# A change to a kernel

A Trainium2 kernel in raw Bass. Each change is traced through the code before it is run; then its result is given, and at the end why.

## The inputs

From the reference program:

~~~python
D_MODEL = 1024
BATCH = 1
SEQ = 256
DEPTH = 1
N_META = 16
MIX_WIDTH = D_MODEL
POOL_WIDTH = MIX_WIDTH // 2
POOL_WINDOWS = (2, 4, 8, 16)
N_POOL_GROUPS = 4
POOL_GROUP = POOL_WIDTH // N_POOL_GROUPS
GLA_HEADS = 4
GLA_VDIM = MIX_WIDTH - POOL_WIDTH
GLA_HEAD_V = GLA_VDIM // GLA_HEADS
GLA_KDIM = GLA_VDIM // 2
GLA_HEAD_K = GLA_KDIM // GLA_HEADS
GATE_RANK = 16
GATE_NORMALIZER = 16.0
CHUNK = 64
N_GROUPS = 4
EXPERTS_PER_GROUP = 4
N_EXPERTS = N_GROUPS * EXPERTS_PER_GROUP
TOP_K_IN_GROUP = 2
EXPERT_HIDDEN = D_MODEL // 4
EPS = 1e-6
IN_COLS = POOL_WIDTH + 2 * GLA_KDIM + 2 * GLA_VDIM + GATE_RANK
SPLIT_POINTS = (POOL_WIDTH,
                POOL_WIDTH + GLA_KDIM,
                POOL_WIDTH + 2 * GLA_KDIM,
                POOL_WIDTH + 2 * GLA_KDIM + GLA_VDIM,
                POOL_WIDTH + 2 * GLA_KDIM + 2 * GLA_VDIM)
DEPTH_2 = 2
GRID_W = 64
CTX_LEN = 256
HEAD_DIM = 64
MIX_WIDTH_2 = D_MODEL
A_HEADS = 6
A_KV = 2
A_WINDOW = 128
A_BLOCK = 128
def setup_inputs(seed=0):
    out = dict(first_inputs(seed))
    for name, value in second_inputs(seed + 1).items():
        if name != "x":
            out[name + "_2"] = value
    return out
def setup_inputs(seed=0):
    import zlib
    import numpy as np
    out = dict(_drawn_inputs(seed))
    spreads = {}
    factors = {'b_router_group': 6.407,
     'b_router_expert': 8.0,
     'b_ada_2': 2.781,
     'norm_ffn1_2': 8.0,
     'norm_mix_2': 8.0,
     'q_norm_glob_2': 8.0,
     'k_norm_glob_2': 8.0,
     'sink_win_2': 8.0,
     'rpb_nbr_2': 8.0,
     'norm_ffn2_2': 8.0,
     'norm_final_2': 2.821}
    for name, (base, spread) in spreads.items():
        noise = np.random.default_rng([zlib.crc32(name.encode()), seed]).standard_normal(out[name].shape)
        drawn = base * np.exp(spread * noise) if base else spread * noise
        out[name] = __import__('jax').numpy.asarray(drawn.astype(out[name].dtype))
    for name, factor in factors.items():
        out[name] = (out[name] * factor).astype(out[name].dtype)
    return out
~~~

## The kernel

This version passes the check below. Parts that the changes do not touch are left out, as marked.

~~~python
from contextlib import ExitStack
import numpy as np
import concourse.bass as bass
from concourse import mybir
ALU = mybir.AluOpType
ACT = mybir.ActivationFunctionType
F32 = mybir.dt.float32
F32R = mybir.dt.float32r
AX_X = mybir.AxisListType.X
P = 128
D = 1024
KD = D // P
N_META, SEQ, CTX = 16, 256, 256
# ... lines 14 to 19 left out
N_GROUPS, PER_GROUP = 4, 4
N_EXPERTS = N_GROUPS * PER_GROUP
HID = D // 4
TILES = N_GROUPS + 1
STEPS = TILES * PER_GROUP
# ... lines 25 to 27 left out
FFN_F = 2816 // P
# ... lines 29 to 41 left out
UNIT = 16 * P
ADA_COLS = 512
# ... lines 44 to 49 left out
VEC_ROWS = sum(n for _, n in VEC.values())
# ... lines 51 to 83 left out
    before = (p[:, None] < p[None, :]) / D
# ... lines 85 to 94 left out
        self.sem, self.base = sem, base
# ... lines 96 to 100 left out
def program(nc, a, out):
    with ExitStack() as ctx:
# ... lines 103 to 111 left out
        def need(eng, sig, n=None):
            v = sig.at(n)
            if isinstance(v, int) and v <= 0:
                return
            eng.wait_ge(sig.sem, v)
# ... lines 117 to 127 left out
        h2 = sb("h2", [P, KD, T2])
        ada_w = sb("ada_w", [P, 2, 2, ADA_COLS])
# ... lines 130 to 134 left out
        vec = sb("vec", [P, VEC_ROWS])
        b_ada = sb("b_ada", [P, 144, 2])
        mod = sb("mod", [P, 144, 2])
        sc_c = sb("sc_c", [P, KD, 2])
# ... lines 139 to 153 left out
        ps = ctx.enter_context(nc.psum_tensor("ps", [P, 8, 512], F32))
# ... lines 155 to 226 left out
        for l in range(2):
            layers.append(dict(
                f1a=streamed("f1a", FFN_F, FFN_F, UNIT), f1b=streamed("f1b", 16, 8, 11 * P),
                q=streamed("q", 4, 4, UNIT), kv=streamed("kv", 5, 5, UNIT), out=streamed("out", 4, 4, UNIT),
                f2a=streamed("f2a", FFN_F, FFN_F, UNIT), f2b=streamed("f2b", 16, 8, 11 * P)))
# ... lines 232 to 238 left out
        def steps_of(v):
            return (2 * v, 2 * v + 1) if v < PER_GROUP else (v + PER_GROUP,)
# ... lines 241 to 270 left out
        ada_mac = signal("ada_mac", 0)
        ada_turned = signal("ada_turned", 0)
# ... lines 273 to 315 left out
        y_ready = [signal("y_ready", 8)]
# ... lines 317 to 323 stand in the diff
            "y_high", "y_low", "place_turned", "place_rows", "row_sums", "fin_means")}
# ... lines 325 to 330 left out
        for l in range(2):
            n = len(score_units(l))
            pairs = 16 if l == 0 else 8
            attn.append(dict(
                units=score_units(l), pairs=pairs, pre_sq=signal("at_pre_sq", 3), pre_pe=signal("at_pre_pe", 15),
# ... lines 336 to 386 left out
        Y_BANKS = (2, 6, 2, 2, 2)
# ... lines 388 to 397 left out
        CTX_ROWS = ((0, 3), (3, 7), (7, 8), (8, 8))
        def plain(k, T):
            return (tmp_a if k % 4 < 2 else tmp_b)[:, k % 2, 0:T]
# ... lines 401 to 409 stand in the diff
            first, count, share = ADA_LINEAR[ada]
            per = 4 // share
            c = i // share
            work = [(first + c, per * (i % share) + q) for q in range(per)] if c < count else []
            return work, first + c - 1 if i % share == 0 and 1 <= c <= count else None
        def ada_at(ada, n):
# ... lines 416 to 422 stand in the diff
                return min(4 * chunks, max(n - start, 0) * quarters // units)
            work = [(first + q // 4, q % 4) for q in range(until(n), until(n + 1))]
            done = until(n - 1) // 4
            return work, first + done - 1 if done > until(n - 2) // 4 else None
        def ada_tail(ada, n):
# ... lines 428 to 430 left out
        def _(sp):
            def rows(dst, src, s):
# ... lines 433 to 436 left out
            def unit(u, parts):
                before = raw_prior[u]
                if before is not None:
                    sp.wait_ge(hi_done.sem, before + 1)
                    sp.wait_ge(lo_done.sem, before + 1)
                for n, (dst, src) in enumerate(parts(eighths(u) if M0 <= u < M1 else raw[:, raw_of[u], :])):
                    sp.dma_start(dst, src).then_inc(ld_first if u == M0 and n < 2 else raw_full[raw_of[u]], 16)
            def linear(stg, w, col0=0, units=None, order=None):
                wv = w.rearrange("(k p) n -> p k n", p=P)
                for i in range(stg["units"]) if units is None else units:
                    def parts(r, i=i):
                        v = r.rearrange("p (k n) -> p k n", k=KD)
                        c = col0 + 2 * P * (order[i] if order else i)
                        return [(v[:, 0:4, :], wv[:, 0:4, c:c + 2 * P]), (v[:, 4:8, :], wv[:, 4:8, c:c + 2 * P])]
                    unit(stg["u0"] + i, parts)
# ... lines 452 to 465 left out
            def down(stg, w, kt2):
                wv = w.rearrange("(k p) n -> p k n", p=P)
                half = (kt2 + 1) // 2
                def body(i):
                    for j in range(4):
                        u = stg["u0"] + 4 * i + j
                        def parts(r, j=j):
                            v = r.rearrange("p (k n) -> p k n", n=P)
                            k0 = kt2 * (j % 2)
# ... lines 475 to 556 left out
        def _(act):
# ... lines 558 to 580 left out
            def ada_load(l, j, quarter):
                if isinstance(j, int):
                    l = j // ADA_CHUNKS
                slot = quarter % 2
                q = 4 * j + quarter
                if quarter == 1:
                    need(act, ada_folded, j)
                else:
                    need(act, ada_mac, 4 * (q - 1))
                k = 2 * quarter
                wv = a["w_ada_2"][l].rearrange("(k p) n -> p k n", p=P)
                c = bass.ds((j - ADA_CHUNKS * l) * ADA_COLS, ADA_COLS)
                act.dma_start(ada_w[:, slot, :, :], wv[:, k:k + 2, c]).then_inc(ada_full[slot], 16)
# ... lines 594 to 599 left out
            def linear(stg, squares=None, ada=None, behind=None, keep_last=0):
                for i in range(stg["units"]):
                    for c, quarter in ada_of_unit(ada, i)[0]:
                        ada_load(0, c, quarter)
                    if squares and i:
                        act.wait_ge(acc_free.sem, acc_free.at(stg["g0"] + i))
                        for k in (2 * i - 2, 2 * i - 1):
                            square(squares[0], k, k % 2, *squares[1:])
                    if squares and squares[0] in CLOSING and i == 2:
                        nc.scalar.activation(root_one[:, :], one, ACT.Sqrt)
                    if i < stg["units"] - keep_last:
                        split_hi(stg["u0"] + i + 2)
                    if behind:
                        behind(i)
# ... lines 614 to 649 left out
            def halves_norm(nm, l, m, after, convert, second=True):
                n, H, F = norm_of[nm], HALVES[nm], WHOLE[nm]
                t0 = 72 * l + 8 * m
                def squares(q):
# ... lines 654 to 739 left out
            def pooled_high(g0, bank):
                act.wait_ge(ev["pooled_sum"], g0 // 2 + 1)
                sc0 = VEC["pool_scale"][0]
                for g in (g0, g0 + 1):
                    nc.scalar.activation(yp_hi[:, g, :], ps[:, bank, SEQ * (g - g0):SEQ * (g - g0) + SEQ], ACT.Identity,
                                         scale=vec[:, sc0 + g:sc0 + g + 1]).then_inc(ev["pooled_hi"], 1)
            def beside_in1(i):
# ... lines 747 to 765 left out
                if i == 4:
                    for n in range(4):
# ... lines 768 to 801 stand in the diff
                c0 = 512 * (j // 4)
                nc.scalar.copy(ut[:, j // 2 % 2, c0:c0 + 512], ps[:, j % 4, :]).then_inc(ev["u_rows"], 1)
            act.wait_ge(ev["g_shift"], 1)
            nc.scalar.activation(r4b[:, :, :], r4a[:, :, :], ACT.Exp).then_inc(ev["g_exp"], 1)
# ... lines 806 to 812 left out
            def hidden_high(i):
                act.wait_ge(ev["hid_turned"], i + 1)
                nc.scalar.copy(ht_hi[:, i % 2, :, :], ps[:, 5, HID * (i % 2):HID * (i % 2) + HID].rearrange("p (k t) -> p k t", k=2)
                               ).then_inc(ev["ht_high"], 1)
            def tile_high(t):
                act.wait_ge(unit_done.sem, down_unit(max(4 * t - 1, 3)) + 1)
                for half in range(2):
# ... lines 820 to 836 stand in the diff
                for i in steps_of(v):
                    if i == steps_of(v)[-1]:
                        act.wait_ge(unit_done.sem, u + 2)
# ... lines 840 to 847 stand in the diff
                    nc.scalar.activation(root_one[:, :], one, ACT.Sqrt)
                split_hi(u + 4)
                if v == VISITS - 1:
                    hidden_high(STEPS - 1)
# ... lines 852 to 856 left out
                if v in (4, 5):
                    if v == 5:
                        act.wait_ge(ev["ctx_half"], 1)
                    for k in range(4 * (v - 4), 4 * (v - 4) + 4):
                        nc.scalar.activation(square_row(k), h2[:, k, SEQ:T2], ACT.Square).then_inc(ev["ctx_sq"], 1)
# ... lines 862 to 897 left out
            for l in range(2):
                L, A = layers[l], attn[l]
                last = l == 1
                TQ = SEQ if last else T2
# ... lines 902 to 907 left out
                def context_rows(i):
                    k0, k1 = CTX_ROWS[i]
# ... lines 910 to 947 left out
                def exps(i):
                    j, t = A["units"][i]
                    b, x, nq = score_banks(l, i), i % 3, len(queries_of(t))
                    act.wait_ge(A["logits"].sem, A["logits"].at(i + 1))
# ... lines 952 to 964 left out
                def yhi(i):
                    p = pair_index(l, i)
                    act.wait_ge(A["o"].sem, A["o"].at(p + 1))
                    nc.scalar.copy(u_hi[:, A["units"][i][0], y_cols(l, i)], ps[:, 6 + p % 2, 0:256]).then_inc(A["yhi"].sem, 1)
                for i in range(N + 5):
# ... lines 970 to 974 left out
                        exps(i)
# ... lines 976 to 982 stand in the diff
                         keep=() if last else (14, 15))
            n = norm_of["end2"]
            act.wait_ge(acc_free.sem, acc_free.at(end_of(layers[1]["f2b"])))
            square("end2", KD - 1, 1, h2, SEQ)
# ... lines 987 to 996 left out
        def _(dve):
# ... lines 998 to 1002 left out
            tt, ts, stt = nc.vector.tensor_tensor, nc.vector.tensor_scalar, nc.vector.scalar_tensor_tensor
            def split_lo(u):
                if u >= N_UNITS:
                    return
                low, full, high = w_view(w_lo, u_lo, u), raw_view(u), w_view(w_hi, u_hi, u)
                if u == M0:
                    dve.wait_ge(ev["first_high"], 1)
                    tt(low[:, 0:4, :], full[:, 0:4, :], high[:, 0:4, :].bitcast(F32), ALU.subtract).then_inc(ev["first_low"], 1)
                    dve.wait_ge(hi_done.sem, u + 1)
                    tt(low[:, 4:KD, :], full[:, 4:KD, :], high[:, 4:KD, :].bitcast(F32), ALU.subtract).then_inc(lo_done.sem, 1)
                    return
                dve.wait_ge(hi_done.sem, u + 1)
                tt(low, full, high.bitcast(F32), ALU.subtract).then_inc(lo_done.sem, 1)
# ... lines 1016 to 1038 stand in the diff
                dve.wait_ge(ada_mac.sem, 16 * j + 16)
                nc.vector.transpose(turned_acc, ada_acc[:, 0:r, :].rearrange("p v n -> p (v n)")).then_inc(ada_turned.sem, 1)
                dve.wait_ge(ada_turned.sem, j + 1)
                need(dve, ada_sum, j)
                nc.vector.reduce_sum(ada_red[:, 0:16 * r], turned_acc.rearrange("p (b i) -> p b i", i=32), AX_X
                                     ).then_inc(ada_folded.sem, 1)
            def ada_out(j):
                dve.wait_ge(ada_sum.sem, j + 1)
                nj = ADA_COLS // P
                v = bass.ds(nj * j, nj)
                r = len(ada_rows(j))
                for b in range(4):
                    q = slice(32 * b, 32 * b + 32)
                    sums = ps[q, 4, 0:16 * r].rearrange("p (v t b) -> p t v b", v=r, b=4)[:, :, :, b]
                    ins = tt(mod[q, v, 0:r], sums, b_ada[q, v, 0:r], ALU.add)
                ins.then_inc(mod_done.sem, 1)
# ... lines 1055 to 1118 left out
            def halves_norm(nm, l, m, nw, after, add_half, convert, second=True):
# ... lines 1120 to 1131 left out
                for k in range(KD):
# ... lines 1133 to 1135 left out
                    if k == 1 and not whole:
                        dve.wait_ge(unit_done.sem, after["u0"] + after["units"])
# ... lines 1138 to 1146 left out
            def ffn_up(stg, sig, T, n_units, ada, before_third=None):
                for n in range(n_units):
# ... lines 1149 to 1151 left out
                    work, complete = ada_at(ada, n)
# ... lines 1153 to 1158 left out
                    for c, quarter in work:
                        ada_quarter(c, quarter)
                complete = ada_tail(ada, n_units)
                if complete is not None:
                    ada_out(complete)
# ... lines 1164 to 1183 stand in the diff
                    c0, c1, v = HALVES[nm][q]
                    return stt(out=h2[:, KD - 1, c0:c1], in0=ps[:, 2 * (g % 2) + q, 0:c1 - c0], scalar=gate[:, KD - 1, v:v + 1],
                               in1=h2[:, KD - 1, c0:c1], op0=ALU.mult, op1=ALU.add)
# ... lines 1187 to 1197 left out
            def add_gated(T):
                def add(m, acc):
                    for v in range(T // SEQ):
                        c0 = SEQ * v
                        g = gate[:, m, v:v + 1] if isinstance(m, int) else gate[:, bass.ds(m, 1), v:v + 1].rearrange("p o t -> p (o t)")
                        ins = stt(out=row(h2, m, c0, c0 + SEQ), in0=acc[:, c0:c0 + SEQ], scalar=g,
                                  in1=row(h2, m, c0, c0 + SEQ), op0=ALU.mult, op1=ALU.add)
                    return ins
                return add
            def linear(stg, take, ada=None, tail=None, behind=None, keep_last=0, units=None):
                for i in range(stg["units"] if units is None else units):
# ... lines 1209 to 1226 stand in the diff
            nc.vector.tensor_copy(h1[:, :, 0:N_META], ps[:, 1, 0:128].rearrange("p (k t) -> p k t", k=KD)
# ... lines 1228 to 1233 left out
            nc.vector.tensor_copy(vec[:, :], ps[:, 0, 0:VEC_ROWS]).then_inc(rows_out.sem, 1)
# ... lines 1235 to 1243 left out
            tt(fin_eps[:, :], vec[:, fin:fin + KD], vec[:, fin:fin + KD], ALU.mult).then_inc(ev["fin_sq"], 1)
# ... lines 1245 to 1247 left out
            tt(glr_lo[:, :, :], glr_raw[:, :, :], glr_hi[:, :, :].bitcast(F32), ALU.subtract).then_inc(ev["low_split"], 1)
# ... lines 1249 to 1305 left out
            def chunk_state(n):
# ... lines 1307 to 1324 left out
            def chunk_out(n):
                dve.wait_ge(ev["o_sum"], n)
                c0, L = CHUNKS[n]
                nc.vector.tensor_copy(oT[:, :, c0:c0 + L], ps[:, 5, 0:256].rearrange("p (h c) -> p h c", h=4)
                                      ).then_inc(ev["o_out"], 1)
# ... lines 1330 to 1336 left out
            for i in range(8):
# ... lines 1338 to 1356 left out
                if i == 5:
                    chunk_state(0)
                    chunk_scores(1)
                    long_windows(0)
                if i == 6:
                    chunk_out(1)
# ... lines 1363 to 1371 stand in the diff
                    chunk_state(3)
            chunk_out(4)
            dve.wait_ge(ev["silu_r"], 1)
            gw = VEC["gla_norm"][0]
# ... lines 1376 to 1384 stand in the diff
                dve.wait_ge(ev["o_spread"], j + 1)
                tt(oT[:, 2 * j:2 * j + 2, N_META:T1], proj1[:, 12 + 2 * j:14 + 2 * j, N_META:T1],
                   ps[:, 6 + j, :].rearrange("p (h t) -> p h t", h=2), ALU.mult).then_inc(ev["gla_out"], 1)
            for j in range(2):
# ... lines 1389 to 1404 stand in the diff
            nc.vector.tensor_copy(lgT[:, :], ps[0:20, 6, 0:SEQ]).then_inc(ev["logits_out"], 1)
            dve.wait_ge(ev["logits_turned"], 1)
# ... lines 1407 to 1423 left out
            tt(r4a[:, :, :], lg[:, :, 0:4], spread(r1a[:, :]), ALU.subtract).then_inc(ev["g_shift"], 1)
# ... lines 1425 to 1429 left out
            tt(at4[:, :, :], at4[:, :, :], spread(r1b[:, :]), ALU.subtract).then_inc(ev["e_shift"], 1)
# ... lines 1431 to 1482 left out
            def modulation(l, nw, m):
# ... lines 1484 to 1486 left out
                for v in range(1 if l == 1 and m == 6 else 2):
                    ins = stt(out=coef[:, :, v], in0=mod[:, t0 + 8:t0 + 16, v], scalar=1.0, in1=vec[:, w0:w0 + 8],
                              op0=ALU.add, op1=ALU.mult)
                link(ins)
            def gates(l, m, by):
                t0 = 72 * l + 8 * m + 16
                need(dve, mod_done, {0: 6, 3: 12, 6: 18}[m] + ADA_CHUNKS * l)
                r = 1 if l == 1 and m >= 3 else 2
                link(ts(gate[:, :, 0:r], mod[:, t0:t0 + 8, 0:r], by, None, ALU.mult))
            def hidden_low(i):
                dve.wait_ge(ev["ht_high"], i + 1)
                tt(ht_lo[:, i % 2, :, :], ps[:, 5, HID * (i % 2):HID * (i % 2) + HID].rearrange("p (k t) -> p k t", k=2),
                   ht_hi[:, i % 2, :, :].bitcast(F32), ALU.subtract).then_inc(ev["ht_low"], 1)
            def tile_rest(t):
                for half in range(2):
                    dve.wait_ge(ev["y_high"], 2 * t + half + 1)
                    tt(tile_out(t, 1)[:, 4 * half:4 * half + 4, :], ps[:, Y_BANKS[t] + half, :].rearrange("p (d t) -> p d t", d=4),
                       tile_out(t, 0)[:, 4 * half:4 * half + 4, :].bitcast(F32), ALU.subtract).then_inc(ev["y_low"], 1)
            def gated(i):
                t, e = tile_of(i), (i // 2 if i < 2 * PER_GROUP else i) % PER_GROUP
                dve.wait_ge(ev["m_silu"], i + 1)
                stt(out=hid[:, i % 2, :], in0=gated_up[:, i % 2, :], scalar=share[:, t, e:e + 1],
                    in1=ps[:, i % 2, HID:2 * HID], op0=ALU.mult, op1=ALU.mult).then_inc(ev["m_hid"], 1)
# ... lines 1510 to 1515 left out
            for v in range(VISITS):
                work, complete = ada_at("moe", v)
                pair, u = len(steps_of(v)) > 1, gate_unit(v)
# ... lines 1519 to 1527 stand in the diff
                        for k in range(*CONTEXT_ROWS[v - 1]):
                            low_row("l0a", 0, 0, k)
                for i in steps_of(v):
# ... lines 1531 to 1545 stand in the diff
                if v in (4, 8, 12):
                    for t in (0, 1) if v == 4 else (v // 4,):
# ... lines 1548 to 1589 left out
            for l in range(2):
                L, A = layers[l], attn[l]
                last = l == 1
                TQ = SEQ if last else T2
                if last:
                    before = layers[0]["f2b"]
# ... lines 1596 to 1603 left out
                def context_rows(i):
                    k0, k1 = CTX_ROWS[i]
# ... lines 1606 to 1634 left out
                def logits(i):
# ... lines 1636 to 1649 left out
                        tt(by_head(shifted), by_head(low), sk, ALU.add).then_inc(A["logits"].sem, 1)
                    else:
                        ts(low, top, -1.0, None, ALU.mult).then_inc(A["logits"].sem, 1)
# ... lines 1653 to 1666 left out
                def ylo(i):
# ... lines 1668 to 1670 left out
                    tt(u_lo[:, j, y_cols(l, i)], ps[:, 6 + p % 2, 0:256], u_hi[:, j, y_cols(l, i)].bitcast(F32),
                       ALU.subtract).then_inc(A["ylo"].sem, 1)
# ... lines 1673 to 1684 left out
                def add_h2(i, acc):
                    for t in range(2):
                        for v in range(TQ // SEQ):
                            m, c0 = 2 * i + t, SEQ * v
# ... lines 1689 to 1695 stand in the diff
                ffn_down(L["f2b"], add_gated(TQ), None if last else "f2b", keep=0 if last else 2)
            n = norm_of["end2"]
# ... lines 1698 to 1705 left out
        def _(pool):
# ... lines 1707 to 1712 left out
            def ffn_up(sig, T, n_units, hi, lo, behind=None):
                for n in range(n_units):
                    pool.wait_ge(sig["hi"].sem, sig["hi"].at(n + 1))
                    tt(lo[:, n, 0:T], tmp_b[:, n % 2, 0:T], hi[:, n, 0:T].bitcast(F32), ALU.subtract).then_inc(sig["lo"].sem, 1)
# ... lines 1717 to 1748 left out
            for l in range(2):
                TQ = SEQ if l == 1 else T2
# ... lines 1751 to 1768 left out
        def _(pe):
            mm = nc.tensor.matmul
            def turn(dst, src, n):
                return nc.tensor.transpose(dst, src, ident[0:n, 0:n])
# ... lines 1773 to 1786 left out
            def mean_square(nm, k, slot, T, start, stop):
                n = norm_of[nm]
                pe.wait_ge(n["sq"].sem, n["sq"].at(k + 1))
                mm(ps[:, 5, 0:T], ones_d, tmp_b[:, slot, 0:T], start=start, stop=stop).then_inc(n["ms"].sem, 1)
# ... lines 1791 to 1804 left out
            def spread_factor(nm, q, bank, slot):
                n = norm_of[nm]
                pe.wait_ge(n["rstd"].sem, n["rstd"].at(q + 1))
                for t in range(2):
                    ins = mm(ps[:, bank, P * t:P * t + P], tok_inv[:, slot, t:t + 1].to_broadcast([P, P]), ident[:, :],
                             start=True, stop=True)
                ins.then_inc(n["spread"].sem, 1)
# ... lines 1812 to 1821 stand in the diff
                        pe.wait_ge(ready.sem, ready.at(k + 1))
                        for t in range(2):
                            ins = products(ps[:, 2 * g + t, 0:T], slot, [cols(t, k)], rows_of(u_hi, u_lo, k, 1, T, c0), T,
# ... lines 1825 to 1867 left out
            def close_linear(stg, nm, i):
                u, g = stg["u0"] + i, stg["g0"] + i
                begin(u, g)
                for q, (c0, c1, v) in enumerate(HALVES[nm]):
                    w = c1 - c0
                    rows = [(u_hi[:, k, c0:c1], u_lo[:, k, c0:c1]) for k in range(KD)]
                    for t in range(2):
                        acc = ps[:, 2 * (g % 2) + q, w * t:w * t + w]
# ... lines 1876 to 1884 left out
            def close_down(stg, nm, hi, lo, kt2):
# ... lines 1886 to 1888 left out
                for q, (c0, c1, v) in enumerate(HALVES[nm]):
                    acc = ps[:, 2 * (g % 2) + q, 0:c1 - c0]
                    rows = [(hi[:, k, c0:c1], lo[:, k, c0:c1]) for k in range(2 * kt2)]
# ... lines 1892 to 1904 left out
            def linear(stg, T, ready=None, squares=None, ada=None, tail=None, behind=None, i0=0, c0=0, opening=None, units=None):
                for i in range(i0, stg["units"] if units is None else units):
                    u, g = stg["u0"] + i, stg["g0"] + i
                    if opening and T == T2:
                        if i == 0:
                            open_two(opening, u, g, linear_cols)
                        if i < 2:
                            continue
                    begin(u, g)
                    if opening and i == 0:
                        open_halves(opening, u, g % 2, linear_cols, 1,
                                    {1: lambda: half_mean_squares(opening, 1), 7: lambda: spread_factor(opening, 1, 6, 1)})
                    else:
                        two_tiles(u, g % 2, lambda t, k: 2 * P * k + P * t, T, ready if i == 0 else None, c0)
                    if i == 0 and tail is not None:
                        ada_sums(tail)
                    complete = ada_of_unit(ada, i)[1]
                    if complete is not None:
                        ada_sums(complete)
                    if behind:
                        behind(i)
# ... lines 1926 to 1931 left out
            def ffn_up(stg, T, n_units, ada, opening=None, halves=2, whole=False, n0=0, before_third=None):
# ... lines 1933 to 1946 left out
                complete = ada_tail(ada, n_units)
# ... lines 1948 to 2239 left out
            def up_part(i, k, v, last):
# ... lines 2241 to 2243 left out
                acc = wide(i % 2)
                high, low = two_eighths(u, w_hi, u_hi, j), two_eighths(u, w_lo, u_lo, j)
                mm(acc, m_hi, high, start=(k == 0), stop=False)
                mm(acc, m_lo, high, start=False, stop=False)
                ins = mm(acc, m_hi, low, start=False, stop=(k == KD - 1))
                if last and k % 4 == 3:
# ... lines 2250 to 2263 stand in the diff
                if e == 0 and t >= 2:
# ... lines 2265 to 2267 left out
                for half in range(2):
                    acc = wide(Y_BANKS[t] + half)
# ... lines 2270 to 2309 left out
            for v in range(1, VISITS):
                steps, before = steps_of(v), steps_of(v - 1)
                begin(gate_unit(v), None)
                for n, i in enumerate(steps):
                    if i >= 2:
                        pe.wait_ge(ev["m_hid"], i - 1)
                    if i == STEPS - PER_GROUP:
                        pe.wait_ge(ev["xb_high"], 2)
# ... lines 2318 to 2327 stand in the diff
                        pe.wait_ge(ev["shares_out"], 2)
                    if complete == 3:
                        pe.wait_ge(ev["ctx_root"], 1)
                    ada_sums(complete)
# ... lines 2332 to 2347 left out
                for i in before:
                    down_part(i, v - 1, i == before[-1])
                if v == 2:
                    pe.wait_ge(mod_done.sem, mod_done.at(1))
                    slot_shares(2, TILES)
# ... lines 2353 to 2359 stand in the diff
            scatter(3, 0, TILES - 1)
            for k in range(4):
# ... lines 2362 to 2368 left out
            pe.wait_ge(ev["m_hid"], STEPS)
# ... lines 2370 to 2385 left out
            for l in range(2):
                L, A = layers[l], attn[l]
                last = l == 1
                TQ = SEQ if last else T2
# ... lines 2390 to 2475 left out
                def values(i):
# ... lines 2477 to 2482 left out
                    n, k0, c0 = (SEQ, 2, 0) if t is None else (P, 0, P * t)
# ... lines 2484 to 2507 left out
                for i in range(3, N + 4):
# ... lines 2509 to 2517 left out
                        turns(i - 3)
# ... lines 2519 to 2525 stand in the diff
                else:
                    close_linear(L["out"], f"l{l}c", 3)
                ffn_up(L["f2a"], TQ, FFN_F, None if last else "f2a", opening=f"l{l}c", halves=TQ // SEQ,
# ... lines 2529 to 2577 left out
~~~

## The check

Each version is built for the chip and then run in the instruction-level simulator with its race detector on. The run must end, and the outputs must be finite and agree with the reference within bounds. A version can fail by a data race, a semaphore race, a deadlock, NaN or inf, wrong values, a read of memory that it has not written, or a refusal by the build. The simulator fills memory that was never written with NaN and refuses most reads of bytes that still belong to an earlier tile. The race detector takes semaphore waits and drains, with what follows from them, as order. Queue order serves between TensorE's matmuls and transposes, except in the row-tile case below; on another engine it does not order a compute instruction's write after an earlier compute instruction's read, whatever the distance. It also counts as data races, when nothing orders them, two engines on one PSUM bank and 32-partition quadrant, reads included; two matmuls from different row tiles of one tiling mode into one bank and quadrant; and two Pool instructions in which different Q7 cores both read or both write the same 16 partitions, the cores being counted from each operand's start partition. A wait on an engine's compute instruction covers its earlier compute instructions. Most reads of SBUF or PSUM bytes last written under another tensor's name are refused, padding included.

## Change 1, to the kernel above

~~~diff
--- before.py
+++ after.py
@@ -317,7 +317,7 @@
         ev = {k: sem("ev_" + k) for k in (
             "low_zero", "low_split", "low_sum", "low_out", "win_zero", "windows", "z_sum", "z_ln", "b_sum", "exps",
             "keys", "pooled_sum", "pooled_hi", "pooled_out", "o_inv", "o_spread", "gla_high", "sel_set", "chunk_turned", "chunk_rows", "scores", "scores_out", "causal",
-            "o_sum", "o_out", "chunk_state", "state", "silu_r", "o_sq", "o_ms", "o_root", "r_split", "gla_out", "gla_hi", "gated", "logits", "logits_out", "logits_turned", "g_shift", "g_exp",
+            "o_sum", "o_out", "chunk_state", "state", "silu_r", "o_sq", "o_ms", "o_root", "sc_made", "r_split", "gla_out", "gla_hi", "gated", "logits", "logits_out", "logits_turned", "g_shift", "g_exp",
             "out_left", "out_right", "fin_sq", "ctx_ms", "ctx_root", "ctx_rstd", "e_shift", "e_exp",
             "u_turned", "u_rows", "group_hot", "positions", "counts", "places", "last_places", "order_known", "gathered", "x_high", "x_low",
             "spilled", "xb_high", "xb_low", "shares", "slot_shares", "shares_out", "first_high", "first_low", "ctx_sq", "ctx_half", "m_silu", "first_gate", "m_hid", "hid_turned", "ht_high", "ht_low",
@@ -401,9 +401,11 @@
         def scaled(q, k, width):
             return tmp_a[:, k % 4 // 2, SEQ * (k % 2):SEQ * (k % 2) + width]
         IN1 = (0, 2, 3, 4, 5, 1, 6, 7)
-        ADA = {"f1a": (4, 8, 8, 5, 1), "f1b": (12, 2, 2, 3, 0), "f2a": (17, 8, 8, 5, 1), "f2b": (25, 2, 2, 3, 0),
-               "l1_f1a": (27, 8, 17, 10, 2), "l1_f1b": (35, 1, 2, 3, 0)}
-        ADA_LINEAR = {"q": (14, 2, 2), "out": (16, 1, 2), None: (0, 0, 1)}
+        ADA = {"f1a": (4, 8, 17, 10, 1), "f1b": (12, 3, 1, 1, 0), "f2a": (16, 8, 17, 10, 1), "f2b": (24, 3, 1, 1, 0),
+               "l1_f1a": (27, 8, 9, 5, 2), "l1_f1b": (35, 1, 1, 1, 0)}
+        MOE_QUARTERS = (5, 6, 8, 10, 13, 14, 15, 16)
+        VISIT_LOADS = {1: (7, 8), 2: (9, 10), 3: (11, 12), 4: (13,), 5: (14,), 6: (15,)}
+        ADA_LINEAR = {"q": (15, 1, 4), None: (0, 0, 1)}
         def ada_rows(j):
             return (0,) if j >= ADA_CHUNKS + 10 else (0, 1)
         def ada_of_unit(ada, i):
@@ -416,7 +418,7 @@
             if ada is None:
                 return [], None
             if ada == "moe":
-                q0, q1 = (3, 5) if n == 0 else (3 * n + 2, 3 * n + 5) if n < 4 else (n + 10, n + 11) if n < 6 else (0, 0)
+                q0, q1 = MOE_QUARTERS[n:n + 2] if n + 1 < len(MOE_QUARTERS) else (0, 0)
                 return [(q // 4, q % 4) for q in range(q0, q1)], {1: 0, 3: 1, 4: 2, 8: 3}.get(n)
             first, chunks, quarters, units, start = ADA[ada]
             def until(n):
@@ -768,34 +770,36 @@
                         chunk_rows(n)
                 if i == 5:
                     chunk_rows(4)
+                    nc.scalar.activation(sc_c[:, :, 0], vec[:, 0:8], ACT.Silu)
+                    nc.scalar.activation(sc_c[:, :, 1], vec[:, 8:16], ACT.Silu).then_inc(ev["sc_made"], 1)
+                    ada_load(0, 0, 0)
+                    ada_load(0, 0, 1)
                 if i == 6:
                     pooled_high(2, 4)
-                    nc.scalar.activation(sc_c[:, :, 0], vec[:, 0:8], ACT.Silu)
-                    nc.scalar.activation(sc_c[:, :, 1], vec[:, 8:16], ACT.Silu)
-                    ada_load(0, 0, 0)
-                    ada_load(0, 0, 1)
+                    ada_load(0, 0, 2)
                     act.wait_ge(acc_free.sem, acc_free.at(7))
                     nc.scalar.activation(proj1[:, 12:14, N_META:T1], proj1[:, 12:14, N_META:T1], ACT.Silu)
                 if i == 7:
                     act.wait_ge(acc_free.sem, acc_free.at(8))
                     nc.scalar.activation(proj1[:, 14:16, N_META:T1], proj1[:, 14:16, N_META:T1], ACT.Silu).then_inc(ev["silu_r"], 1)
+                    ada_load(0, 0, 3)
             linear(st_in1, behind=beside_in1)
             act.wait_ge(ev["o_out"], 4)
             nc.scalar.activation(proj1[:, 0:4, N_META:T1], oT[:, :, N_META:T1], ACT.Square).then_inc(ev["o_sq"], 1)
             nc.scalar.activation(root_one[:, :], one, ACT.Sqrt)
             act.wait_ge(ev["o_ms"], 1)
             nc.scalar.activation(head_inv[:, :], ps[:, 4, 0:8], ACT.Sqrt, bias=eps).then_inc(ev["o_root"], 1)
-            ada_load(0, 0, 2)
+            ada_load(0, 1, 0)
             for j in range(2):
                 act.wait_ge(ev["gla_out"], j + 1)
                 nc.scalar.copy(u_hi[:, 4 + 2 * j:6 + 2 * j, N_META:T1], oT[:, 2 * j:2 * j + 2, N_META:T1]).then_inc(ev["gla_high"], 1)
             linear(st_out1, ("ffn1", h1, SEQ, N_META), keep_last=2)
-            ada_load(0, 0, 3)
+            ada_load(0, 1, 1)
             act.wait_ge(acc_free.sem, acc_free.at(end_of(st_out1)))
             for k in (KD - 2, KD - 1):
                 square("ffn1", k, k % 2, h1, SEQ, N_META)
             plain_high_rows("ffn1", SEQ)
-            ada_load(0, 1, 0)
+            ada_load(0, 1, 2)
             for j in range(8):
                 act.wait_ge(ev["u_turned"], j + 1)
                 ut = ut_lo if j % 2 else ut_hi
@@ -820,17 +824,13 @@
                     nc.scalar.copy(tile_out(t, 0)[:, 4 * half:4 * half + 4, :],
                                    ps[:, Y_BANKS[t] + half, :].rearrange("p (d t) -> p d t", d=4)).then_inc(ev["y_high"], 1)
             for v in range(VISITS):
-                loads = ada_at("moe", v)[0]
+                loads = [(q // 4, q % 4) for q in VISIT_LOADS.get(v, ())]
                 u = gate_unit(v)
-                pair = len(steps_of(v)) > 1
                 if v:
+                    for i in steps_of(v - 1):
+                        hidden_high(i)
                     if loads:
                         ada_load(0, *loads[0])
-                    hidden_high(steps_of(v - 1)[0])
-                    if pair:
-                        ada_load(0, *loads[1])
-                    if len(steps_of(v - 1)) > 1:
-                        hidden_high(steps_of(v - 1)[1])
                     if v - 1 in CONTEXT_ROWS and v == VISITS - 1:
                         high_rows("l0a", 0, 0, *CONTEXT_ROWS[v - 1])
                     split_hi(u + 3)
@@ -840,8 +840,8 @@
                     else:
                         act.wait_ge(ev["first_gate"], v + 1)
                     nc.scalar.activation(gated_up[:, i % 2, :], ps[:, i % 2, 0:HID], ACT.Silu).then_inc(ev["m_silu"], 1)
-                    if pair and i == 2 * v and v:
-                        ada_load(0, *loads[2])
+                    if len(loads) > 1 and i == 2 * v:
+                        ada_load(0, *loads[1])
                 if v == 0:
                     split_hi(u + 3)
                 if v == VISITS - 1:
@@ -976,7 +976,7 @@
                     if i == 1:
                         u = L["out"]["u0"] + 1
                         split_hi(u)
-                linear(L["out"], (f"l{l}c", h2, TQ), ada=None if last else "out", keep_last=1)
+                linear(L["out"], (f"l{l}c", h2, TQ), keep_last=1)
                 halves_norm(f"l{l}c", l, 6, end_of(L["out"]), next_two(L["out"])[1:])
                 ffn_up(L["f2a"], L["sig"][1], TQ, FFN_F, hf_hi, None if last else "f2a")
                 ffn_down(L["f2b"], None if last else "f2b", ("end2", h2, SEQ) if last else ("l1a", h2, T2), out_row if last else None,
@@ -1016,23 +1016,25 @@
             def next_lo(stg, i, j, per=4):
                 split_lo(stg["u0"] + per * i + j + 2)
             def ada_quarter(j, quarter):
+                ada_half(j, quarter, 0)
+                ada_half(j, quarter, 1)
+                if quarter == 3:
+                    ada_fold(j)
+            def ada_half(j, quarter, kk):
                 slot = quarter % 2
                 dve.wait_ge(ada_full[slot], 32 * j + 16 * (quarter // 2) + 16)
                 rows, acc = ada_rows(j), ada_acc
-                for kk in range(2):
-                    k = 2 * quarter + kk
-                    for v in rows:
-                        if k == 0:
-                            if v == 0:
-                                need(dve, ada_turned, j)
-                            ins = ts(acc[:, v, :], ada_w[:, slot, kk, :], sc_c[:, k, v:v + 1], None, ALU.mult)
-                        else:
-                            dve.wait_ge(ada_mac.sem, 16 * j + 2 * k + (v - 1 if len(rows) == 2 else 0))
-                            ins = stt(out=acc[:, v, :], in0=ada_w[:, slot, kk, :], scalar=sc_c[:, k, v:v + 1],
-                                      in1=acc[:, v, :], op0=ALU.mult, op1=ALU.add)
-                        ins.then_inc(ada_mac.sem, 2 // len(rows))
-                if quarter == 3:
-                    ada_fold(j)
+                k = 2 * quarter + kk
+                for v in rows:
+                    if k == 0:
+                        if v == 0:
+                            need(dve, ada_turned, j)
+                        ins = ts(acc[:, v, :], ada_w[:, slot, kk, :], sc_c[:, k, v:v + 1], None, ALU.mult)
+                    else:
+                        dve.wait_ge(ada_mac.sem, 16 * j + 2 * k + (v - 1 if len(rows) == 2 else 0))
+                        ins = stt(out=acc[:, v, :], in0=ada_w[:, slot, kk, :], scalar=sc_c[:, k, v:v + 1],
+                                  in1=acc[:, v, :], op0=ALU.mult, op1=ALU.add)
+                    ins.then_inc(ada_mac.sem, 2 // len(rows))
             def ada_fold(j):
                 r = len(ada_rows(j))
                 turned_acc = ada_w[:, 1, :, :].rearrange("p k n -> p (k n)")[:, 0:r * ADA_COLS]
@@ -1164,20 +1166,20 @@
             def ffn_down(stg, add, ada, behind=None, keep=0):
                 for n in range(16):
                     work, complete = ada_at(ada, n)
-                    if complete is not None:
-                        ada_out(complete)
                     if n % 2 and n < 16 - keep:
                         dve.wait_ge(unit_done.sem, stg["u0"] + n + 1)
                         add(n // 2, ps[:, 2 * ((stg["g0"] + n // 2) % 2), :]).then_inc(acc_free.sem, 1)
                     early = keep and n == 15 - keep
                     if early:
                         next_lo(stg, 0, n)
-                    for c, quarter in work:
-                        ada_quarter(c, quarter)
                     if behind:
                         behind(n)
                     elif n < 16 - keep and not early:
                         next_lo(stg, 0, n)
+                    if complete is not None:
+                        ada_out(complete)
+                    for c, quarter in work:
+                        ada_quarter(c, quarter)
             def add_half_down(stg, nm):
                 g = stg["g0"] + stg["groups"] - 1
                 def add(q):
@@ -1209,18 +1211,16 @@
                     if i == 0 and tail is not None:
                         ada_out(tail)
                     work, complete = ada_of_unit(ada, i)
-                    if complete is not None:
-                        ada_out(complete)
                     u, g = stg["u0"] + i, stg["g0"] + i
                     dve.wait_ge(unit_done.sem, u + 1)
                     take(i, ps[:, 2 * (g % 2):2 * (g % 2) + 2, :]).then_inc(acc_free.sem, 1)
                     convert = i < stg["units"] - keep_last
-                    if convert and i == 0:
+                    if convert:
                         split_lo(u + 2)
+                    if complete is not None:
+                        ada_out(complete)
                     for c, quarter in work:
                         ada_quarter(c, quarter)
-                    if convert and i:
-                        split_lo(u + 2)
                     if behind:
                         behind(i)
             dve.wait_ge(turned.sem, turned.at(1))
@@ -1363,9 +1363,12 @@
                     chunk_scores(2)
                     chunk_state(1)
                     long_windows(1)
+                    dve.wait_ge(ev["sc_made"], 1)
+                    ada_quarter(0, 0)
                     chunk_out(2)
                     chunk_scores(3)
                     chunk_state(2)
+                    ada_quarter(0, 1)
                     chunk_out(3)
                     pooled_low(2, 4)
                     chunk_scores(4)
@@ -1376,9 +1379,10 @@
             dve.wait_ge(ev["o_out"], 4)
             stt(out=proj1[:, 12:16, N_META:T1], in0=oT[:, :, N_META:T1], scalar=vec[:, gw:gw + 1], in1=proj1[:, 12:16, N_META:T1],
                 op0=ALU.mult, op1=ALU.mult).then_inc(ev["gated"], 1)
-            ada_quarter(0, 0)
+            ada_quarter(0, 2)
             dve.wait_ge(ev["o_root"], 1)
             nc.vector.reciprocal(head_inv[:, :], head_inv[:, :]).then_inc(ev["o_inv"], 1)
+            ada_half(0, 3, 0)
             dve.wait_ge(ev["gated"], 1)
             dve.wait_ge(ev["o_sq"], 1)
             for j in range(2):
@@ -1389,16 +1393,17 @@
                 dve.wait_ge(ev["gla_high"], j + 1)
                 tt(u_lo[:, 4 + 2 * j:6 + 2 * j, N_META:T1], oT[:, 2 * j:2 * j + 2, N_META:T1],
                    u_hi[:, 4 + 2 * j:6 + 2 * j, N_META:T1].bitcast(F32), ALU.subtract).then_inc(y_ready[0].sem, 4)
+            ada_half(0, 3, 1)
             def add_h1(i, acc):
                 return tt(h1[:, 2 * i:2 * i + 2, N_META:T1], acc[:, :, 0:SEQ], h1[:, 2 * i:2 * i + 2, N_META:T1], ALU.add)
             def split_router(i):
                 if i == 1:
-                    ada_quarter(0, 1)
+                    ada_fold(0)
                 if i == 2:
                     dve.wait_ge(ld_router, 64)
                     link(nc.vector.tensor_copy(wr_hi[:, :, :], wr[:, :, :]))
                     tt(wr_lo[:, :, :], wr[:, :, :], wr_hi[:, :, :].bitcast(F32), ALU.subtract).then_inc(ev["r_split"], 1)
-                    ada_quarter(0, 2)
+                    ada_quarter(1, 0)
             linear(st_out1, add_h1, behind=split_router, keep_last=2)
             plain_rows("ffn1", SEQ, N_META, VEC["norm_ffn"][0])
             dve.wait_ge(ev["logits"], 1)
@@ -1519,9 +1524,11 @@
                 if v == 3:
                     shares_of(2, TILES, 2)
                 if v:
+                    if v in (2, 3):
+                        ada_quarter(*work[0])
                     for i in steps_of(v - 1):
                         hidden_low(i)
-                    if pair:
+                    if v == 1:
                         ada_quarter(*work[0])
                     split_lo(u + 3)
                     if v - 1 in CONTEXT_ROWS and v == VISITS - 1:
@@ -1531,15 +1538,15 @@
                     gated(i)
                     if complete is not None and i == steps_of(v)[0]:
                         ada_out(complete)
-                    if pair and v and i == 2 * v:
+                    if len(work) == 3 and i == 2 * v:
                         ada_quarter(*work[1])
                 if v == 0:
+                    split_lo(u + 3)
                     ada_quarter(*work[0])
-                    split_lo(u + 3)
                 if v == VISITS - 1:
                     hidden_low(STEPS - 1)
                 split_lo(u + 4)
-                if work:
+                if v and work:
                     ada_quarter(*work[-1])
                 if 0 < v < VISITS - 1:
                     split_lo(u + 5)
@@ -1689,7 +1696,7 @@
                             ins = stt(out=h2[:, m, c0:c0 + SEQ], in0=acc[:, t, c0:c0 + SEQ], scalar=gate[:, m, v:v + 1],
                                       in1=h2[:, m, c0:c0 + SEQ], op0=ALU.mult, op1=ALU.add)
                     return ins
-                linear(L["out"], add_h2, None if last else "out", units=4 if last else 3, keep_last=1)
+                linear(L["out"], add_h2, units=4 if last else 3, keep_last=1)
                 halves_norm(f"l{l}c", l, 6, "ffn2", L["out"], add_half_linear(L["out"], f"l{l}c"), next_two(L["out"])[1:])
                 ffn_up(L["f2a"], L["sig"][1], TQ, FFN_F, None if last else "f2a")
                 gates(l, 6, 0.5)
@@ -1812,10 +1819,10 @@
             def two_tiles(u, g, cols, T, ready=None, c0=0, inside=None):
                 slot = u % 2
                 if ready is None:
-                    for t, k0, k1 in ((0, 0, 4), (0, 4, KD), (1, 0, KD)):
+                    for t, k0, k1 in ((0, 0, KD), (1, 0, 4), (1, 4, KD)):
                         ins = products(ps[:, 2 * g + t, 0:T], slot, [cols(t, k) for k in range(k0, k1)],
                                        rows_of(u_hi, u_lo, k0, k1 - k0, T, c0), T, k0 == 0, k1 == KD)
-                        if t == 0 and k1 == 4 and inside is not None:
+                        if t == 1 and k1 == 4 and inside is not None:
                             ada_sums(inside)
                 else:
                     for k in range(KD):
@@ -2250,14 +2257,15 @@
                     ins.then_inc(unit_done.sem, 1)
                 elif k == KD - 1:
                     ins.then_inc(ev["first_gate"], 1)
-            def turn_hidden(i):
-                pe.wait_ge(ev["m_hid"], i + 1)
-                if i:
-                    pe.wait_ge(ev["ht_low"], i)
-                for k in range(2):
-                    c0 = HID * (i % 2) + P * k
-                    ins = turn(ps[:, 5, c0:c0 + P], hid[:, i % 2, P * k:P * k + P], P)
-                ins.then_inc(ev["hid_turned"], 1)
+            def turn_hidden(steps):
+                pe.wait_ge(ev["m_hid"], steps[-1] + 1)
+                if steps[0]:
+                    pe.wait_ge(ev["ht_low"], steps[0])
+                for i in steps:
+                    for k in range(2):
+                        c0 = HID * (i % 2) + P * k
+                        ins = turn(ps[:, 5, c0:c0 + P], hid[:, i % 2, P * k:P * k + P], P)
+                ins.then_inc(ev["hid_turned"], len(steps))
             def down_part(i, v, last):
                 u, t, e = down_unit(v), tile_of(i), v % PER_GROUP
                 pe.wait_ge(ev["ht_low"], i + 1)
@@ -2318,10 +2326,10 @@
                         pe.wait_ge(ev["xb_low"], 2)
                     for k in range(4):
                         up_part(i, k, v, i == steps[-1])
-                        if n == 0 and k == 1:
-                            turn_hidden(before[0])
+                        if k == 1 and len(before) == 1:
+                            turn_hidden(before)
                 if len(before) > 1:
-                    turn_hidden(before[1])
+                    turn_hidden(before)
                 complete = ada_at("moe", v)[1]
                 if complete is not None:
                     if complete == 1:
@@ -2353,7 +2361,7 @@
                 if v in (13, 14):
                     pe.wait_ge(ev["place_rows"], TILES)
                     scatter(v - 13, 0, TILES - 1)
-            turn_hidden(STEPS - 1)
+            turn_hidden((STEPS - 1,))
             scatter(2, 0, TILES - 1)
             begin(down_unit(VISITS - 1), None)
             down_part(STEPS - 1, VISITS - 1, True)
@@ -2519,7 +2527,7 @@
                     if i >= 4:
                         values(i - 4)
                 open_out(6, KD)
-                linear(L["out"], TQ, squares=f"l{l}c", ada=None if last else "out", i0=1, units=4 if last else 3)
+                linear(L["out"], TQ, squares=f"l{l}c", i0=1, units=4 if last else 3)
                 if last:
                     half_mean_squares("l1c", 0)
                     spread_factor("l1c", 0, 5, 0)
~~~

### Trace

1. Hunks in order.
   - `ev`: adds semaphore `sc_made`.
   - Tables: `ADA`, `MOE_QUARTERS`, `VISIT_LOADS` and `ADA_LINEAR` reassign modulation quarters (`ada_w` slots 0/1, `ada_full`, `ada_mac`).
   - `ada_at("moe")`: takes its range from `MOE_QUARTERS`.
   - ScalarE: `sc_c` and the chunk 0 loads move to `i == 5`, 6 and 7; later loads shift by two quarters.
   - ScalarE visits: both `hidden_high` calls come first (PSUM bank 5), then the loads.
   - ScalarE `out`: loses its ada work.
   - VectorE: `ada_quarter` is split into `ada_half` and `ada_fold`.
   - VectorE `ffn_down` and `linear`: `ada_out` and quarters move behind the add and the split.
   - VectorE in1/out1: chunk 0 is spread out by hand.
   - VectorE visits: quarters are placed anew.
   - VectorE and TensorE `out`: ada argument removed.
   - TensorE `two_tiles`: `ada_sums(inside)` moves into the second tile.
   - TensorE: `turn_hidden` takes a list and turns a pair at once (bank 5, `hid_turned`, `ht_low`).

2. Do the tables cover each chunk once? The moe part ends at quarter 15, which completes chunks 0 to 3. `f1a` covers 4..11, `f1b` 12..14, `q` 15, `f2a` 16..23, `f2b` 24..26, `l1_f1a` 27..34, and `l1_f1b` 35. `f1a`: `until(19)` = 18*17//10 = 30 and `until(20)` = 32, so chunk 11 completes at n = 21, inside the 22 units. `f1b`: `until(n)` = min(12, n), with completions at n = 5, 9 and 13. `l1_f1a`: `until(20)` = 18*9//5 = 32. There is no gap or repeat.

3. Is `sc_c` written before its new early read? ScalarE writes both columns, and the second carries `.then_inc(ev["sc_made"], 1)`. VectorE has `dve.wait_ge(ev["sc_made"], 1)` before `ada_quarter(0, 0)`. The wait covers the first activation too, so this read is ordered.

4. Chunk 0, by numbers. Loads (0,0,0) and (0,0,1) have no positive wait. Load (0,0,2) waits `ada_mac` 4, from quarter 0; load (0,0,3) waits 8, from quarter 1 in VectorE's `i == 6` block. Quarter (0,2) waits `ada_full[0]` at 32. Half (0,3,0) waits `ada_full[1]` at 32 and `ada_mac` at 12. Half (0,3,1), at k = 7, waits 14, and the fold waits 16. Load (0,1,0) waits 12; quarter 2 precedes VectorE's `o_root` wait, and ScalarE increments `o_root` before that load. Load (0,1,1) waits for one fold, done at out1's `i == 1`. Load (0,1,2) waits 20, from `ada_quarter(1, 0)` at `i == 2`. No cycle shows in these lines.

5. Visit loads against visit quarters. VectorE takes 5 | 6,7 | 8,9 | 10,11,12 | 13 | 14 | 15. Load 7 at v = 1 waits 24, from quarter 5 at v = 0. Load 8 waits 28, from quarter 6, which VectorE does before `gated(2)`. Load 9 waits fold 1, at the end of v = 1; load 11 waits 40, from quarter 9 at the end of v = 2; load 12 waits 44, from quarter 10 early in v = 3. Load 13 waits fold 2, done with quarter 11; load 15 waits 56, from quarter 13. No buffer half is overwritten early.

6. Can the later `turn_hidden` deadlock? At v = 1 TensorE runs steps 2 and 3. Step 3 needs `m_hid` 2, given by VectorE at v = 0. It then turns (0, 1) with `m_hid` 2. ScalarE's `hidden_high(0)` waits for that, while the up steps wait for no visit-1 `hidden_high`. At v = 3 the pair is (4, 5): `m_hid` 6 and `ht_low` 4, both from v = 2. There is no cycle.

7. Does the pair turn overwrite bank 5 while it is being read? `pe.wait_ge(ev["ht_low"], steps[0])` asks for all earlier steps: 2 for the pair (2, 3). Reads of earlier contents are over, so that write is safe.

8. What orders the two readers of bank 5 within a pair? ScalarE now runs
   `for i in steps_of(v - 1): hidden_high(i)`, where `hidden_high(i)` waits `ev["hid_turned"], i + 1`, reads `ps[:, 5, HID * (i % 2):...]` and increments `ht_high`. VectorE's `hidden_low(i)` waits `ev["ht_high"], i + 1`, reads the same columns of `ps[:, 5, ...]` and increments `ht_low`.
   Before the change, `turn_hidden(1)` waited `ht_low` ≥ 1, and only then raised `hid_turned` to 2. So `hidden_high(1)` followed `hidden_low(0)` through TensorE.
   Now one instruction does `ins.then_inc(ev["hid_turned"], len(steps))`, taking the count from 0 to 2. At v = 1, `hidden_high(0)` passes at 1 and makes `ht_high` 1. That releases `hidden_low(0)` on VectorE, reading bank 5 columns 0..255. On ScalarE `hidden_high(1)` has its threshold 2 already met and reads bank 5 columns 256..511, with no wait on `ht_low`.

9. Could another line close it? In the new ScalarE loop nothing stands between the two `hidden_high` calls; the load that once stood there is moved after them. `hidden_low(0)` needs only the first copy. Both engines read all 128 partitions, so all four quadrants of bank 5 are shared. Disjoint columns do not help: the Trainium skill's PSUM page measures ScalarE reads against VectorE reads in one bank and quadrant as collisions even at disjoint columns, and the check counts reads. The same happens for pairs (2, 3), (4, 5) and (6, 7), at v = 2, 3 and 4.

10. Remaining places. `two_tiles` keeps start at k = 0 and stop at KD for each bank, and `ada_sums` uses bank 4, outside banks 0 to 3. In `ffn_down` and `linear`, the deferred `ada_out` follows an accumulator release, so TensorE is not held there. Where `ada_sums` stands in TensorE's `ffn_down` is left out.

11. Forecast: schedules and counts hold, but merging the pair's turn removes the only order between `hidden_low` of the first step and `hidden_high` of the second. At visit 1 ScalarE and VectorE read PSUM bank 5 with nothing between them, on every schedule as far as ordering goes. A data race report is expected.

Verdict before the run: it fails with a data race (chance of passing: 4 in 100).

### Result

The version failed with a data race.

~~~text
PsumBankConflict: PSUM bank conflict (core 0): DVE READ(ps) and the earlier Activation READ(ps) both use PSUM bank 5, partitions 0-31, and nothing orders them: the earlier instruction is Activation instruction #140 and engine DVE is only synchronized with Activation instructions through #139.
Prior Instruction I-1614 : ACT TensorCopy wait:S[ev_hid_turned]>=2 out=[dt.float32r@ht_hi_88_set+256:[[512, 128], [1, 256]]] in=[dt.float32@ps_set+2816:[[4096, 128], [1, 256]]]  update:S[ev_ht_high]++1
Current Instruction I-4317 : DVE TensorTensor wait:S[ev_ht_high]>=1 out=[dt.float32r@ht_lo_89_set:[[512, 128], [1, 256]]] in=[dt.float32@ps_set+2560:[[4096, 128], [1, 256]], dt.float32@ht_hi_88_set:[[512, 128], [1, 256]]] op=AluOpType.subtract  update:S[ev_ht_low]++1
~~~

## Trying a fix

Step 8 found it: with `hid_turned` already at 2, ScalarE's `hidden_high(1)` (I-1614, instruction #140) and VectorE's `hidden_low(0)` (I-4317, released by `ht_high` 1, hence only #139) both read bank 5. The second copy needs its own wait on the first step's `ht_low`.

~~~diff
--- before.py
+++ after.py
@@ -817,4 +817,6 @@
             def hidden_high(i):
                 act.wait_ge(ev["hid_turned"], i + 1)
+                if i:
+                    act.wait_ge(ev["ht_low"], i)
                 nc.scalar.copy(ht_hi[:, i % 2, :, :], ps[:, 5, HID * (i % 2):HID * (i % 2) + HID].rearrange("p (k t) -> p k t", k=2)
                                ).then_inc(ev["ht_high"], 1)
~~~

Each later copy now follows the previous step's `hidden_low`, for all four pairs; for single steps `turn_hidden` already implies that order. `hidden_low(i - 1)` needs only `ht_high` i, and the quarters placed before it at visits 2 and 3 were loaded one visit earlier, so no cycle shows. The merged turn stays. The remaining risk is a second fault in the later modulation schedule, which the first run never reached. Chance of passing: 80 in 100.

The patched version passed the check.

The pass confirms the cause and that the added wait closes no cycle in the simulator; the patched version was not run on a chip. It cures the fault: `hidden_high(i)` now waits for `ht_low` i. It gives up the unbroken pair of ScalarE copies, since the second waits for VectorE again. The pair turn and the moved loads stay. At visit 3 the try's reading of VectorE also rests on `shares_of(2, TILES, 2)`, which stands before `hidden_low` and whose body is left out; the pass answers for it in the simulator.

## Why change 1 failed

The rule is that two engines' reads of one PSUM bank and quadrant must be ordered; it comes from the check. Before the change, TensorE's separate turn of the second step carried that order between ScalarE and VectorE.

The Trainium skill's PSUM page agrees: ScalarE reads overlapping VectorE reads raised `PSUM_COLLISION` and mostly got wrong data. On a chip the results can be harmed when the reads overlap in time; that was not run.

The trace in hindsight. The forecast was right. Steps 8 and 9 decided it and hold: step 8 gives the lost order, step 9 the shared bank and quadrants. Step 1 errs in a detail without weight here: `ada_fold` stood before the change, and `ada_quarter` stays and calls the new `ada_half` twice.

Step 10 leaned on left-out lines: the body of `ada_sums` is not printed, and bank 4 rests on the `ps[q, 4, ...]` that `ada_out` reads. Its place in TensorE's `ffn_down` is also left out. The patched version keeps the modulation schedule of steps 2 to 5, the pair turn of steps 6 and 7, and the moves of step 10. Its simulator pass settles those doubts for the check, not for the chip.

To carry over. When separate per-step increments are merged into one, look for the order between two other engines that the removed intermediate wait carried, and check PSUM readers by bank and quadrant, even where their columns are disjoint.
